# A change to a kernel

A Trainium2 kernel in raw Bass. Each change is traced through the code before it is run; then its result is given, and at the end why.

## The inputs

From the reference program:

~~~python
D_MODEL = 1024
BATCH = 1
SEQ = 512
DEPTH = 1
EPS = 1e-6
HG_HEADS = 8
HG_DK = 128
HG_DV = D_MODEL // HG_HEADS
HG_KW = HG_HEADS * HG_DK
HG_VW = HG_HEADS * HG_DV
HG_CHUNK = 32
CONV_WIDTH = D_MODEL
CONV_K = 31
IN_SIZES = (HG_KW, HG_KW, HG_VW, HG_VW, CONV_WIDTH, CONV_WIDTH, D_MODEL, D_MODEL)
IN_SPLITS = tuple(int(s) for s in np.cumsum(IN_SIZES)[:-1])
N_IN = sum(IN_SIZES)
PEER_HEADS = 8
PEER_NKEYS = 128
PEER_EXPERTS = PEER_NKEYS * PEER_NKEYS
PEER_DQ = 256
PEER_TOPK = 16
PEER_BLOCK = 128
DEPTH_2 = 2
N_MIXERS = 3
HEAD_DIM = 64
BLOCK = 128
D_FF = 4 * D_MODEL
A_HEADS = D_MODEL // HEAD_DIM
A_GROUPS = ((128, 1, 6), (512, 4, 5), (2048, 16, 5))
B_HEADS = D_MODEL // (2 * HEAD_DIM)
C_HEADS = D_MODEL // HEAD_DIM
C_KV_HEADS = 4
C_GROUP = C_HEADS // C_KV_HEADS
GRID_W = 64
ROPE_THETA = 10000.0
AXIS_ROPE_DIM = HEAD_DIM // 2
NUM_BUCKETS = 32
REL_MAX_DISTANCE = 1024
REL_BIAS_HEADS = A_HEADS
_drawn_inputs = setup_inputs
def setup_inputs(seed=0):
    out = dict(first_inputs(seed))
    for name, value in second_inputs(seed + 1).items():
        if name != "x":
            out[name + "_2"] = value
    return out
def setup_inputs(seed=0):
    import zlib
    import numpy as np
    out = dict(_drawn_inputs(seed))
    spreads = {}
    factors = {'ada_b': 2.876,
     'norm1_g': 6.731,
     'hg_norm_g': 8.0,
     'conv_b': 7.927,
     'conv_ln_g': 8.0,
     'conv_ln_b': 8.0,
     'norm2_g': 6.133,
     'norm_mix_g_2': 4.848,
     'norm_final_g_2': 8.237,
     'b_lambda_2': 4.903,
     'b_subln_g_2': 46.441,
     'norm_mlp_g_2': 3.424}
    for name, (base, spread) in spreads.items():
        noise = np.random.default_rng([zlib.crc32(name.encode()), seed]).standard_normal(out[name].shape)
        drawn = base * np.exp(spread * noise) if base else spread * noise
        out[name] = jnp.asarray(drawn.astype(out[name].dtype))
    for name, factor in factors.items():
        out[name] = (out[name] * factor).astype(out[name].dtype)
    return out
~~~

## The kernel

This version passes the check below. Parts that the changes do not touch are left out, as marked.

~~~python
from contextlib import ExitStack, contextmanager
import numpy as np
import concourse.bass as bass
from concourse import mybir
from concourse.alu_op_type import AluOpType as ALU
P = 128
T = 512
D = 1024
KT = D // P
TT = T // P
EPS = 1e-6
HEADS = 8
CONV_K = 31
LEVELS = (64, 32, 16, 8, 4, 2, 1)
PEER_HEADS, NKEYS, TOPK = 8, 128, 16
SLOTS = PEER_HEADS * TOPK
A_HEADS = 16
A_GROUPS = ((128, 1, 6), (512, 4, 5), (2048, 16, 5))
B_HEADS = 8
GROUPS = 16
PER_TILE = 7
LAMBDA_INIT = 0.8 - 0.6 * float(np.exp(-0.3))
NEG = -1.0e30
LOWEST = -3.0e38
# ... lines 25 to 35 stand in the diff
                  ("conv_b", 8), ("ln_g", 8), ("ln_b", 8), ("norm2", 8), ("final", 8), ("mix0", 8), ("mix1", 8),
                  ("mlp0", 8), ("mlp1", 8), ("final2", 8), ("subln", 1)):
    COLS[_name] = _n
    _n += _w
NCOLS = _n
RS_NORM = (0, 10, 11, 12, 13, 14, 23, 24)
RS_HEAD, RS_LN, RS_B = 1, 9, 15
SPLIT_NORM = {0: 0, 1: 1, 3: 2, 4: 3, 5: 4, 6: 5}
class Steps:
    def __init__(self, eng, sem):
        self.eng, self.sem, self.count, self.regs = eng, sem, 0, []
    def value(self):
        v = self.count
        for reg, per in self.regs:
            v = reg * per + v
        return v
    def mark(self, ins):
        ins.then_inc(self.sem, 1)
        self.count += 1
    def wait(self):
        self.eng.wait_ge(self.sem, self.value())
# ... lines 57 to 62 stand in the diff
        with self.eng.Fori(0, n) as i:
            self.regs.append((i, per))
            yield i
# ... lines 66 to 72 stand in the diff
    AX = mybir.AxisListType
    v_, s_, g_, t_ = nc.vector, nc.scalar, nc.gpsimd, nc.tensor
    ctx = ExitStack()
    with ctx:
# ... lines 77 to 83 left out
        def sem(name):
            return ctx.enter_context(nc.semaphore(name))
        ps = ctx.enter_context(nc.psum_tensor("ps", [P, 8, 512], F32))
        hT = sb("hT", [P, KT, T])
        BF16 = mybir.dt.bfloat16
        uT, uT_r = both("uT", [P, KT, T])
        ring, ring_r = both("ring", [P, RING, KT, P])
        high_w = sb("high_w", [P, RING, KT, P], F32R)
        sq, sq_r = both("sq", [P, KT, T])
        st = sb("st", [P, 4, T])
        ms, sr, rt, rstd = (st[:, n, :] for n in range(4))
        cc = sb("cc", [P, NCOLS])
        cst = sb("cst", [P, 2 * P])
        ones = sb("ones", [P, P])
        act_out = sb("act_out", [P, 1, T])
        rbs = sb("rbs", [35, 16])
        ada = sb("ada", [P, 48])
        small = sb("small", [P, 96])
# ... lines 102 to 107 left out
        sb("rest", [P, 27520 - 20000 - KT * T])
        ident, iota = cst[:, 0:P], cst[:, P:2 * P]
        def view(at, *shape):
            n = int(np.prod(shape))
            a = arena[:, at:at + n]
            if len(shape) == 1:
                return a
            names = "abcd"[:len(shape)]
            return a.rearrange("p (" + " ".join(names) + ") -> p " + " ".join(names),
                               **{names[k]: shape[k] for k in range(1, len(shape))})
        og, cv, sga, sgb = (view(4096 * n, KT, T) for n in range(4))
        og_r, cv_r, sga_r = parts[:3]
        at = 4096
# ... lines 121 to 127 stand in the diff
        lamt = view(25956, 64)
        qb = view(at, 2, T)
        kb = view(at + 1024, 2, T)
        vb = view(at + 2048, 2, TT, P)
        gb = view(at + 3072, 2, T)
# ... lines 133 to 145 left out
        sg = view(16384, 2, T)
        glu = view(16384 + 1024, T + 32)
        mu = view(16384 + 2048, T)
# ... lines 149 to 191 left out
        w_slot = [sem(f"w_slot{i}") for i in range(RING)]
        hi_ready, lo_ready = sem("hi_ready"), sem("lo_ready")
        gemm_done = sem("gemm_done")
        bank_free = [sem(f"bank_free{i}") for i in range(BANKS)]
        x_in, c_in, in_ready = sem("x_in"), sem("c_in"), sem("in_ready")
        dve_step, ones_set = sem("dve_step"), sem("ones_set")
# ... lines 198 to 203 stand in the diff
        f_ready, lf_ready, b_ready, ek_ready = sem("f_ready"), sem("lf_ready"), sem("b_ready"), sem("ek_ready")
        off_ready, off_done, soff_ready = sem("off_ready"), sem("off_done"), sem("soff_ready")
        d_ready, e_ready, x_ready = sem("d_ready"), sem("e_ready"), sem("x_ready")
        lvl_done, lvl_evac, v_free = sem("lvl_done"), sem("lvl_evac"), sem("v_free")
        o_copied, osq_ready, og_ready = sem("o_copied"), sem("osq_ready"), sem("og_ready")
        cv_ready, mean_done, xc_ready, cvn_ready, cvs_ready = (sem(n) for n in (
            "cv_ready", "mean_done", "xc_ready", "cvn_ready", "cvs_ready"))
        m_ready, lnsq_ready, upre = sem("m_ready"), sem("lnsq_ready"), sem("upre")
        shifted, x_high, warm = sem("shifted"), sem("x_high"), sem("warm")
        sc_done, sc_sb, ky_in = sem("sc_done"), sem("sc_sb"), sem("ky_in")
        gate_in, gate_exp, slot_ready, slot_tr = (sem(n) for n in (
            "gate_in", "gate_exp", "slot_ready", "slot_tr"))
        hot_ready, gmm_done, g_evac, g_out = (sem(n) for n in (
# ... lines 217 to 228 left out
        al_ready, alb_done, alb_sb = sem("al_ready"), sem("alb_done"), sem("alb_sb")
        bsq_ready = sem("bsq_ready")
        out_done, carried = sem("out_done"), sem("carried")
        block = ctx.enter_context(nc.Block())
        def col(name, k=0):
            return cc[:, COLS[name] + k:COLS[name] + k + 1]
        @block.sync
        def _(sp):
            for j in range(RING):
                sp.dma_start(ring[:, j], panels[j]).then_inc(w_slot[j], 16)
            with sp.Fori(0, 8 * Q_END // RING - 1) as i:
# ... lines 240 to 246 stand in the diff
        def _(pe):
            not_split = [8 * Q_HEADS]
            def start_panel(q8, j, split, unit=8):
                if unit == 4:
                    pe.wait_ge(lo_ready, q8 * 4 + (j + 1 - not_split[0]))
                    pe.wait_ge(bank_free[j], q8 * 1 + 0)
                    return
                if split:
                    pe.wait_ge(lo_ready, q8 * 8 + (j + 1 - not_split[0]))
                else:
                    pe.wait_ge(w_slot[j % RING], q8 * 32 + 16 * (j // RING + 1))
                if not (isinstance(q8, int) and q8 * 2 + j // BANKS == 0):
                    pe.wait_ge(bank_free[j % BANKS], q8 * 2 + j // BANKS)
            def panel(q8, j, x, n=T, unit=8, ready=None):
                split = isinstance(x, tuple)
                start_panel(q8, j, split, unit)
                out = ps[:, j % BANKS, 0:n]
                for k in range(KT):
                    if ready:
                        pe.wait_ge(ready[0], ready[1] + k + 1)
                    if split:
                        wh, wl = (w[:, j % RING, k, :] for w in (high_w, ring_r))
                        xh, xl = (part[:, k, :] for part in x)
                        t_.matmul(out, wh, xh, start=(k == 0), stop=False)
                        t_.matmul(out, wh, xl, start=False, stop=False)
                        last = t_.matmul(out, wl, xh, start=False, stop=(k == KT - 1))
                    else:
                        last = t_.matmul(out, ring[:, j % RING, k, :], x[:, k, 0:n], start=(k == 0), stop=(k == KT - 1))
                last.then_inc(gemm_done, 1)
            def panel_tok(q8, j, x):
                start_panel(q8, j, True)
                for tt in range(TT):
                    out = ps[:, j % BANKS, tt * P:(tt + 1) * P]
                    for k in range(KT):
# ... lines 281 to 284 left out
                        last = t_.matmul(out, xh, wl, start=False, stop=(k == KT - 1))
                last.then_inc(gemm_done, 1)
            def stat(idx, tiles, ready, at):
                if idx:
                    pe.wait_ge(rs_ms, idx)
                for k, tile in enumerate(tiles):
                    pe.wait_ge(ready, at + k + 1)
# ... lines 292 to 298 stand in the diff
                pe.wait_ge(sq_ready, KT * r + k + 1)
                ins = t_.matmul(ps[:, 4, :], ones[:], sq[:, k, :], start=(k == 0), stop=(k == KT - 1))
                if k == KT - 1:
                    ins.then_inc(stat_done, 1)
# ... lines 303 to 309 left out
            for tab in range(2):
                for half in range(2):
                    last = t_.matmul(ps[0:16, 4 + 2 * tab + half, :], rbs[:], ohs[:, tab, half * 512:half * 512 + 512],
                                     start=True, stop=True)
            last.then_inc(tab_done, 1)
# ... lines 315 to 325 stand in the diff
                pe.wait_ge(off_ready, h * 1 + 1)
                t_.matmul(ps[:, 5, 0:P], koff[:, 0, :], qoff[:, 0, :], start=True, stop=True)
                t_.matmul(ps[:, 5, P:2 * P], koff[:, 2, :], qoff[:, 3, :], start=True, stop=True).then_inc(off_done, 1)
                t_.matmul(ps[:, 6, 0:2 * P], koff[:, 3, :], qoff[:, 1:3, :], start=True, stop=True)
                t_.matmul(ps[:, 6, 2 * P:4 * P], koff[:, 1, :], qoff[:, 1:3, :], start=True, stop=True).then_inc(off_done, 1)
            def head_level(h, hh, n):
                bank = 7 if n % 2 == 0 else 5
# ... lines 333 to 338 left out
                for tt in range(TT):
# ... lines 340 to 343 left out
                    last = t_.matmul(ps[:, bank, tt * P:(tt + 1) * P], a, b, start=True, stop=True)
                last.then_inc(lvl_done, 1)
            PAIRS = {(0, 1): 0, (2, 3): 1, (0, 2): 2, (0, 3): 3, (1, 2): 4, (1, 3): 5}
            def head_pv(h, hh):
                pe.wait_ge(soff_ready, h * 2 + 2)
                pe.wait_ge(lvl_evac, h * 8 + 9)
                for j in range(TT):
                    for i in range(j + 1):
                        S = sd[:, hh, j, :] if i == j else soff[:, hh, PAIRS[i, j], :]
                        last = t_.matmul(ps[:, 6, j * P:(j + 1) * P], vb[:, hh, i, :], S, start=(i == 0), stop=(i == j))
                last.then_inc(v_free, 1)
            def head_stat(h):
                pe.wait_ge(rs_ms, h * 1 + RS_HEAD)
                pe.wait_ge(osq_ready, h * 1 + 1)
                t_.matmul(ps[:, 4, :], ones[:], osq[:], start=True, stop=True).then_inc(stat_done, 1)
            def head_gemm(q8, j0, n, ready=None):
                if n == 2:
# ... lines 361 to 381 stand in the diff
            for n in range(4):
                head_gemm(Q_HEADS, 0, n, None if n else normed(0))
# ... lines 384 to 400 stand in the diff
            gates_panel(Q_GATES, 1)
# ... lines 402 to 418 stand in the diff
            last.then_inc(mean_done, 1)
            for j in range(KT):
                if j == 4:
                    stat(RS_LN, [sq[:, k, :] for k in range(KT)], lnsq_ready, 0)
                panel(Q_WA, j, (uT_r, og_r), ready=None if j else (in_ready, 0))
            for j in range(KT):
                panel(Q_WB, j, (cvh, cv_r), ready=None if j else (in_ready, KT))
# ... lines 426 to 431 left out
            for b in range(BANKS):
                pe.wait_ge(bank_free[b], 2 * (Q_WQ + 2))
            pe.wait_ge(ky_in, 16)
            for hp in range(16):
                if hp >= 4:
                    pe.wait_ge(sc_sb, hp - 3)
                for tt in range(TT):
                    last = t_.matmul(ps[:, hp % 4, tt * P:(tt + 1) * P], qpeer[:, hp, tt * P:(tt + 1) * P], ky[:, hp, :],
# ... lines 440 to 442 left out
            for tt in range(TT):
# ... lines 444 to 447 left out
                for n in range(3):
                    last = t_.transpose(ps[:, 4, n * P:(n + 1) * P], slot[:, n, :], ident)
# ... lines 450 to 593 left out
        def _(act):
# ... lines 595 to 598 left out
            def taken(q8, j):
                act.wait_ge(gemm_done, q8 * 8 + (j + 1))
            def high(q8, j):
                if isinstance(q8, int) and 8 * q8 + j >= 8 * Q_END:
                    return
                act.wait_ge(w_slot[j % RING], q8 * 32 + 16 * (j // RING + 1))
                s_.activation(high_w[:, j % RING], ring[:, j % RING], ACT.Copy).then_inc(hi_ready, 1)
            def root(idx, n):
                s_.activation(small[:, 94:95], ones[:, 0:1], ACT.Sqrt).then_inc(warm, 1)
                act.wait_ge(warm, n + 1)
                act.wait_ge(rs_ms, idx + 1)
                s_.activation(sr[:], ms[:], ACT.Sqrt).then_inc(rs_sqrt, 1)
            def square(r, k):
                if k == 0:
                    if r:
                        act.wait_ge(stat_done, RS_NORM[r])
# ... lines 615 to 621 stand in the diff
            def last_before(r, q):
                for j in range(KT):
                    taken(q, j)
                    high(q, j + 3)
# ... lines 626 to 633 left out
            def high_x(r):
                n = KT * SPLIT_NORM[r]
                if r < 2:
                    for k in range(KT):
                        act.wait_ge(upre, n + k + 1)
                        s_.activation(sq[:, k, :], sq[:, k, :], ACT.Identity,
                                      bias=ada[:, 24 * r + k:24 * r + k + 1]).then_inc(shifted, 1)
                for k in range(KT):
# ... lines 642 to 645 left out
                    s_.activation(uT_r[:, k, :], sq[:, k, :], ACT.Copy).then_inc(x_high, 1)
            act.wait_ge(ones_set, 1)
            act.wait_ge(c_in, 16 * 6)
            s_.activation(small[:, 0:8], cc[:, COLS["c"]:COLS["c"] + 8], ACT.Silu).then_inc(silu_c, 1)
# ... lines 650 to 652 left out
            act.wait_ge(tab_sb, 4)
            act.dma_start(btab.rearrange("s h x -> h s x"), gtab).then_inc(tab_dram, 16)
# ... lines 655 to 665 stand in the diff
                taken(Q_HEADS, j)
                high(Q_HEADS, 4 + j)
# ... lines 668 to 671 left out
                act.wait_ge(o_copied, t * 1 + 2)
                s_.activation(osq[:], ob[:], ACT.Square).then_inc(osq_ready, 1)
# ... lines 674 to 679 stand in the diff
                act.wait_ge(f_ready, h * 1 + 1)
                act.wait_ge(og_ready, h * 1 + 1)
                s_.activation(eb[:], ps[:, 0, :], ACT.Exp, scale=-1.0).then_inc(bank_free[0], 1)
                taken(q8, j0 + 1)
                s_.activation(qb[:, hh, :], ps[:, 1, :], ACT.Copy).then_inc(bank_free[1], 1)
                taken(q8, j0 + 2)
# ... lines 686 to 694 stand in the diff
                s_.activation(eq[:, P:T], bb[:, P:T], ACT.Exp)
                for n in range(3):
                    s_.activation(ek[:, n * P:(n + 1) * P], bb[:, n * P:(n + 1) * P], ACT.Exp, scale=-1.0,
                                  bias=bb[:, n * P + P - 1:n * P + P])
                s_.activation(small[:, 40:42], bb[:, 2 * P - 1:3 * P:P], ACT.Exp).then_inc(ek_ready, 1)
                for n in range(7):
                    if n == 1 and before:
                        head_out(h + (-1))
                    if n == 2:
                        act.wait_ge(off_done, h * 2 + 1)
                        s_.activation(soff[:, hh, 0:2, :], ps[:, 5, 0:2 * P].rearrange("p (a b) -> p a b", a=2), ACT.Copy).then_inc(soff_ready, 1)
# ... lines 706 to 711 stand in the diff
                    s_.activation(db[:, n % 2, :], db[:, n % 2, :], ACT.Exp).then_inc(e_ready, 1)
                if ahead >= 2:
# ... lines 714 to 754 stand in the diff
                s_.activation(sq[:, k, :], cv[:, k, :], ACT.Square).then_inc(lnsq_ready, 1)
                if k in (3, 5, 7):
                    taken(Q_WA, (k - 3) // 2)
                    high(Q_WA, (k - 3) // 2 + 3)
# ... lines 759 to 997 left out
        def _(ve):
            S = Steps(ve, dve_step)
            def taken(q8, j):
                ve.wait_ge(gemm_done, q8 * 8 + (j + 1))
            def evacuated(q8, j):
                ve.wait_ge(bank_free[j % BANKS], q8 * 2 + (j // BANKS + 1))
# ... lines 1004 to 1012 left out
            def rsqrt(idx, width, bank=4):
                ve.wait_ge(stat_done, idx * 1 + 1)
                v_.tensor_scalar(ms[:], ps[:, bank, :], 1.0 / width, EPS, ALU.mult, ALU.add).then_inc(rs_ms, 1)
                newton(idx)
# ... lines 1017 to 1043 left out
            for n in range(2):
                S.done(v_.tensor_tensor_reduce(out=lamt[:], in0=lam[:, 2 * n, :], in1=lam[:, 2 * n + 1, :], scale=1.0, scalar=0.0,
                                               op0=ALU.mult, op1=ALU.add, accum_out=lamc[:, n:n + 1]))
            v_.tensor_scalar(subc[:], col("subln"), 1.0 - LAMBDA_INIT, None, ALU.mult).then_inc(lb_sem, 1)
            def gain_of(r):
# ... lines 1049 to 1057 stand in the diff
            def seg(x, L):
                y = x.rearrange("p (s w) -> p s w", w=2 * L)
                n = T // (2 * L)
                return y[:, :, 0:L], y[:, :, L:2 * L], y[:, :, L - 1:L].broadcast_to([P, n, L])
            def head_mean(t):
                ve.wait_ge(stat_done, t * 1 + (RS_HEAD + 1))
                v_.tensor_scalar(ms[:], ps[:, 4, :], 1.0 / P, EPS, ALU.mult, ALU.add).then_inc(rs_ms, 1)
            def head_gate(t, hh):
                newton(t + RS_HEAD)
                ve.wait_ge(o_copied, t * 1 + 2)
                S.done(v_.scalar_tensor_tensor(out=osc, in0=ob[:], scalar=cc[:, t + COLS["hgn"]:t + COLS["hgn"] + 1] if isinstance(t, int)
                                               else cc[:, bass.ds(t * 1 + COLS["hgn"], 1)], in1=rstd[:],
# ... lines 1070 to 1076 stand in the diff
                S.done(v_.reciprocal(fb[:], eb[:]))
                v_.tensor_scalar(fb[:], fb[:], small[:, bass.ds(h * 1 + 16, 1)], small[:, bass.ds(h * 1 + 8, 1)],
                                 ALU.mult, ALU.add).then_inc(f_ready, 1)
                ve.wait_ge(f_ready, h * 1 + 2)
                S.done(v_.tensor_scalar(kb[:, hh, :], fb[:], -1.0, 1.0, ALU.mult, ALU.add))
                ve.wait_ge(lf_ready, h * 1 + 1)
                for n in range(TT):
                    ins = v_.tensor_tensor_scan(out=bb[:, n * P:(n + 1) * P], data0=ones[:], data1=lf[:, n * P:(n + 1) * P],
                                                initial=0.0, op0=ALU.mult, op1=ALU.add)
                ins.then_inc(b_ready, 1)
                ve.wait_ge(b_ready, h * 1 + 1)
                def differences(n):
                    l, r, m = seg(bb, LEVELS[n])
                    dl, dr, _ = seg(db[:, n % 2, :], LEVELS[n])
# ... lines 1091 to 1096 stand in the diff
                S.mark(v_.tensor_tensor(qoff[:, 0:2, :], q[:, P:3 * P].rearrange("p (a b) -> p a b", a=2), eq[:, P:3 * P].rearrange("p (a b) -> p a b", a=2), ALU.mult))
                S.mark(v_.tensor_tensor(qoff[:, 3, :], q[:, 3 * P:], eq[:, 3 * P:], ALU.mult))
                S.done(v_.tensor_tensor(koff[:, 0:3, :], k[:, 0:3 * P].rearrange("p (a b) -> p a b", a=3), ek[:, 0:3 * P].rearrange("p (a b) -> p a b", a=3), ALU.mult))
                v_.tensor_scalar(qoff[:, 2, :], qoff[:, 3, :], small[:, 41:42], None, ALU.mult)
                v_.tensor_scalar(koff[:, 3, :], koff[:, 0, :], small[:, 40:41], None, ALU.mult).then_inc(off_ready, 1)
                for n in range(7):
# ... lines 1103 to 1112 left out
                    ql, qr, _ = seg(q, LEVELS[n])
                    kl, kr, _ = seg(k, LEVELS[n])
# ... lines 1115 to 1120 stand in the diff
                    if n:
                        ve.wait_ge(lvl_evac, h * 8 + (n + 1))
                    bank = 7 if n % 2 == 0 else 5
# ... lines 1124 to 1161 stand in the diff
            S.done(v_.tensor_scalar(mu[:], ps[:, 5, :], 1.0 / D, None, ALU.mult))
            for k in range(KT):
                v_.tensor_tensor(cv[:, k, :], cv[:, k, :], mu[:], ALU.subtract).then_inc(xc_ready, 1)
            for j in range(4):
                taken(Q_WA, j)
                v_.tensor_tensor(sga[:, j, :], sga[:, j, :], ps[:, j % BANKS, :], ALU.mult).then_inc(bank_free[j % BANKS], 1)
            rsqrt(RS_LN, D)
            for k in range(KT):
                v_.scalar_tensor_tensor(out=cv[:, k, :], in0=cv[:, k, :], scalar=col("ln_g", k), in1=rstd[:],
                                        op0=ALU.mult, op1=ALU.mult).then_inc(cvn_ready, 1)
                if k % 2:
                    j = 4 + k // 2
                    taken(Q_WA, j)
                    v_.tensor_tensor(sga[:, j, :], sga[:, j, :], ps[:, j % BANKS, :], ALU.mult).then_inc(bank_free[j % BANKS], 1)
            for k in range(KT):
                ve.wait_ge(cvs_ready, k + 1)
                split_to(cvh[:, k, :], cv_r[:, k, :], cv[:, k, :]).then_inc(in_ready, 1)
# ... lines 1179 to 1184 left out
            def residual(q8, j, gain=None):
                taken(q8, j)
                if gain is not None:
                    ins = v_.scalar_tensor_tensor(out=hT[:, j, :], in0=ps[:, j % BANKS, :], scalar=ada[:, gain + j:gain + j + 1],
                                                  in1=hT[:, j, :], op0=ALU.mult, op1=ALU.add)
                else:
                    ins = v_.tensor_tensor(hT[:, j, :], ps[:, j % BANKS, :], hT[:, j, :], ALU.add)
# ... lines 1192 to 1392 left out
            norm(6, lambda k: col("mlp1", k))
            hidden(2, Q_MLP_B, 4)
            norm(7, lambda k: col("final2", k))
        @block.gpsimd
# ... lines 1397 to 1402 stand in the diff
                po.sem_inc(s, 16)
            with po.Fori(0, N_SPLIT // RING) as i:
                for j in range(RING):
                    po.wait_ge(hi_ready, i * RING + (j + 1))
                    g_.tensor_tensor(ring_r[:, j], ring[:, j], high_w[:, j], ALU.subtract).then_inc(lo_ready, 1)
def lay_out(inputs):
    f = {k: np.asarray(v) for k, v in inputs.items()}
    def pan(w):
        K, N = w.shape
        return w.reshape(K // D, KT, P, N // P, P).transpose(0, 3, 2, 1, 4)
    def hidden(up, down, groups):
        up = up.reshape(groups, 8, P, KT, P)
        out = [up[0]]
        for g in range(groups):
            if g + 1 < groups:
# ... lines 1418 to 1430 stand in the diff
    seq += [*up, *down]
    for s, (qkv, wo) in enumerate((("a_w_qkv_2", "a_w_o_2"), ("b_w_qkv_2", "b_w_o_2"))):
        seq += [pan(f[qkv][0])[0], pan(f[wo][0])[0]]
        seq += hidden(pan(f["mlp_w_in_2"][s])[0], pan(f["mlp_w_out_2"][s]), 4)
    panels = np.concatenate(seq, 0)
# ... lines 1436 to 1439 left out
    cols = np.concatenate([
# ... lines 1441 to 1444 left out
    consts = np.concatenate([np.eye(P, dtype=np.float32), np.tile(np.arange(P, dtype=np.float32), (P, 1))], 1)
    s_, t_ = np.arange(P)[:, None], np.arange(P)[None, :]
    masks = [((s_ // (2 * L) == t_ // (2 * L)) & (s_ % (2 * L) < L) & (t_ % (2 * L) >= L)) for L in LEVELS] + [s_ == t_]
    lmask = np.stack(masks, 1).astype(np.uint32)
    keysT = f["peer_keys"][0].reshape(16, NKEYS, P).transpose(2, 0, 1)
    rel = np.arange(1024) - 511
# ... lines 1451 to 1454 left out
    oh = np.zeros((35, 2, 1024), np.float32)
# ... lines 1456 to 1458 left out
    for g, (win, dil, nh) in enumerate(A_GROUPS):
        side = win // (2 * dil)
        oh[32 + g, 0] = np.where((n <= side * dil) & (n % dil == 0), 0.0, NEG)
        member[g, h0:h0 + nh] = 1.0
        h0 += nh
    return {
# ... lines 1465 to 1470 stand in the diff
    from concourse.bass_utils import run_bass_kernel_spmd
    nc = bacc.Bacc("TRN2", target_bir_lowering=False, num_devices=1)
    arrays, args = {}, []
    for name, a in lay_out(inputs).items():
        arrays[name] = np.ascontiguousarray(a)
        args.append(nc.dram_tensor(name, a.shape, mybir.dt.from_np(a.dtype), kind="ExternalInput").ap())
    F32 = mybir.dt.float32
    outT = nc.dram_tensor("outT", [P, KT, T], F32, kind="ExternalOutput").ap()
    gdram = nc.dram_tensor("gdram", [TT, NKEYS, P, P], F32, kind="Internal").ap()
    btab = nc.dram_tensor("btab", [2, A_HEADS, 1024], F32, kind="Internal").ap()
    strips_dram = nc.dram_tensor("strips_dram", [2 * A_HEADS, P, STRIP], F32, kind="Internal").ap()
    adram = nc.dram_tensor("adram", [8 * GROUPS, P, T], F32, kind="Internal").ap()
# ... lines 1483 to 1486 left out
~~~

## The check

Each version is built for the chip and then run in the instruction-level simulator with its race detector on. The run must end, and the outputs must be finite and agree with the reference within bounds. A version can fail by a data race, a semaphore race, a deadlock, NaN or inf, wrong values, a read of memory that it has not written, or a refusal by the build. The simulator fills memory that was never written with NaN and refuses most reads of bytes that still belong to an earlier tile.

## Change 1, to the kernel above

~~~diff
--- before.py
+++ after.py
@@ -25,11 +25,10 @@
 STRIP = T + (TT - 1) * P
 RING = 4
 BANKS = 4
-Q_ADA1, Q_HEADS, Q_GATES, Q_WA, Q_WB, Q_WOUT, Q_WQ, Q_PEER = 0, 2, 6, 14, 15, 16, 17, 19
-Q_QKV_A, Q_WO_A, Q_MLP_A = 51, 54, 55
-Q_QKV_B, Q_WO_B, Q_MLP_B, Q_END = 63, 66, 67, 75
-WHOLE = 8 * (Q_WA - Q_GATES)
-N_SPLIT = 8 * (Q_END - Q_HEADS) - WHOLE
+Q_ADA1, Q_HEADS, Q_GATES, Q_WA, Q_WB, Q_WOUT, Q_WQ, Q_PEER = 0, 2, 6, 10, 11, 12, 13, 15
+Q_QKV_A, Q_WO_A, Q_MLP_A = 47, 50, 51
+Q_QKV_B, Q_WO_B, Q_MLP_B, Q_END = 59, 62, 63, 71
+N_SPLIT = 8 * (Q_END - Q_HEADS)
 COLS = {}
 _n = 0
 for _name, _w in (("c", 8), ("ada_b", 48), ("norm1", 8), ("lb0", 8), ("lb1", 8), ("hgn", 8), ("conv_w", 8 * CONV_K),
@@ -57,6 +56,11 @@
     def done(self, ins):
         self.mark(ins)
         self.wait()
+    def wait_but_last(self):
+        v = self.count - 1
+        for reg, per in self.regs:
+            v = reg * per + v
+        self.eng.wait_ge(self.sem, v)
     @contextmanager
     def loop(self, n, per):
         at = self.count
@@ -66,7 +70,7 @@
             self.regs.pop()
         assert self.count - at == per, (self.count - at, per)
         self.count = at + n * per
-def build(nc, panels, xT, cols, consts, lmask, keysT, oh, rel, blam, outT, gdram, adram, btab, strips_dram):
+def build(nc, panels, xT, cols, consts, lmask, keysT, oh, rel, blam, ada_rest, outT, gdram, adram, btab, strips_dram):
     F32 = mybir.dt.float32
     U32 = mybir.dt.uint32
     ACT = mybir.ActivationFunctionType
@@ -121,7 +125,10 @@
         ohs = arena[0:35, 20000:22048].rearrange("p (a b) -> p a b", a=2)
         gtab = arena[0:16, 23000:25048].rearrange("p (a b) -> p a b", a=2)
         lm = arena[:, 18944:19968].bitcast(U32).rearrange("p (a b) -> p a b", a=8)
-        osc = view(25100, T)
+        osc = view(25120, T)
+        ada_front = view(4096, 2, 1024)
+        ada_in_buf = [view(24096, 1, 1024), view(26020, 1, 1024)]
+        ada_sum = [sq[:, 7, :], act_out[:, 0, :]]
         ulo = part_x
         cvh = part_x
         lam = view(25700, 4, 64)
@@ -198,6 +205,8 @@
         sq_ready, u_ready = sem("sq_ready"), sem("u_ready")
         stat_done, rs_ms, rs_sqrt = sem("stat_done"), sem("rs_ms"), sem("rs_sqrt")
         silu_c = sem("silu_c")
+        ada_in = [sem(f"ada_in{i}") for i in range(2)]
+        ada_used, ada_done, ada_evac = sem("ada_used"), sem("ada_done"), sem("ada_evac")
         strips_out = sem("strips_out")
         tab_done, tab_sb, tab_dram = sem("tab_done"), sem("tab_sb"), sem("tab_dram")
         lb_sem = sem("lb_sem")
@@ -240,7 +249,7 @@
                 for j in range(RING):
                     sp.wait_ge(gemm_done, i * RING + (j + 1))
                     sp.dma_start(ring[:, j], panels[i * RING + (RING + j)]).then_inc(w_slot[j], 16)
-            sp.wait_ge(u_ready, 72)
+            sp.wait_ge(u_ready, 64)
             sp.dma_start(outT, sq[:]).then_inc(out_done, 16)
             sp.wait_ge(out_done, 16)
         @block.tensor
@@ -292,7 +301,7 @@
                     last = t_.matmul(ps[:, 4, :], ones[:], tile, start=(k == 0), stop=(k == len(tiles) - 1))
                 last.then_inc(stat_done, 1)
             def normed(r):
-                return u_ready, KT * (r + (1 if r else 0))
+                return u_ready, KT * r
             def square_sum(r, k):
                 if k == 0 and r:
                     pe.wait_ge(rs_ms, RS_NORM[r])
@@ -315,11 +324,18 @@
             pe.wait_ge(tab_sb, 1)
             pe.wait_ge(ones_set, 1)
             stat(0, [sq[:, k, :] for k in range(KT)], sq_ready, 0)
-            pe.wait_ge(silu_c, 1)
-            cvec = small[:, 0:8].unsqueeze(2)
-            for j in range(16):
-                panel(j // 8, j % 8, cvec, 1)
             pe.wait_ge(tab_sb, 4)
+            def ada_columns(bank, sums):
+                for o in range(8):
+                    last = t_.matmul(ps[:, bank, o:o + 1], sums(o), ones[:, 0:1], start=True, stop=True)
+                last.then_inc(ada_done, 1)
+            for s in range(2):
+                pe.wait_ge(gemm_done, 8 * s + 8)
+                ada_columns(5 + s, lambda o: ada_front[:, s, o * P:(o + 1) * P])
+            def ada_set(h):
+                pe.wait_ge(ada_used, h * 4)
+                pe.wait_ge(rs_ms, h * 1 + (RS_HEAD - 1))
+                ada_columns(4, lambda o: ada_sum[o // 4][:, (o % 4) * P:(o % 4 + 1) * P])
             def head_off(h):
                 pe.wait_ge(lvl_evac, h * 8 + 1)
                 pe.wait_ge(o_copied, h * 1 + 1)
@@ -361,21 +377,22 @@
                     panel_tok(q8, j0 + 2, (uT_r, ulo))
                 else:
                     panel(q8, j0 + n, (uT_r, ulo), ready=ready)
-            def head_step(h, hh, q8n, jn, nxt=True, before=True):
-                if nxt:
-                    head_gemm(q8n, jn, 0)
-                    head_gemm(q8n, jn, 1)
+            def head_step(h, hh, q8n, jn, before=True, adas=None):
+                if hh == 0 and before:
+                    ada_set(h)
+                head_gemm(q8n, jn, 0)
+                head_gemm(q8n, jn, 1)
                 head_off(h)
                 head_level(h, hh, 0)
+                if hh == 0 and before:
+                    pe.wait_ge(ada_evac, adas)
                 if before:
                     head_stat(h - 1 if isinstance(h, int) else h + (-1))
                 head_level(h, hh, 1)
-                if nxt:
-                    head_gemm(q8n, jn, 2)
+                head_gemm(q8n, jn, 2)
                 for n in (2, 3, 4):
                     head_level(h, hh, n)
-                if nxt:
-                    head_gemm(q8n, jn, 3)
+                head_gemm(q8n, jn, 3)
                 for n in (5, 6, 7):
                     head_level(h, hh, n)
                 head_pv(h, hh)
@@ -384,17 +401,13 @@
             head_step(0, 0, Q_HEADS, 4, before=False)
             with pe.Fori(0, HEADS // 2 - 1) as i:
                 head_step(i * 2 + 1, 1, i + (Q_HEADS + 1), 0)
-                head_step(i * 2 + 2, 0, i + (Q_HEADS + 1), 4)
+                head_step(i * 2 + 2, 0, i + (Q_HEADS + 1), 4, adas=i * 1 + 3)
             def gates_panel(q8, j):
-                if j in (0, 1, 3, 5):
-                    panel(q8, j, uT)
-                else:
-                    panel(q8, j, cvec, 1)
+                panel(q8, j, (uT_r, ulo))
             head_off(7)
             head_level(7, 1, 0)
             head_stat(6)
             head_level(7, 1, 1)
-            pe.wait_ge(u_ready, 2 * KT)
             gates_panel(Q_GATES, 0)
             for n in (2, 3, 4):
                 head_level(7, 1, n)
@@ -402,17 +415,18 @@
             for n in (5, 6, 7):
                 head_level(7, 1, n)
             head_pv(7, 1)
+            ada_set(8)
             gates_panel(Q_GATES, 2)
             gates_panel(Q_GATES, 3)
+            pe.wait_ge(ada_evac, 6)
             head_stat(7)
-            not_split[0] += WHOLE
-            with pe.Fori(0, KT - 1) as i:
+            with pe.Fori(0, KT // 2 - 1) as i:
                 for j in range(4, 8):
                     gates_panel(i + Q_GATES, j)
                 for j in range(4):
                     gates_panel(i + (Q_GATES + 1), j)
             for j in range(4, 8):
-                gates_panel(Q_GATES + KT - 1, j)
+                gates_panel(Q_GATES + KT // 2 - 1, j)
             for k in range(KT):
                 pe.wait_ge(cv_ready, k + 1)
                 last = t_.matmul(ps[:, 5, :], ones[:], cv[:, k, :], start=(k == 0), stop=(k == KT - 1))
@@ -615,7 +629,7 @@
                     else:
                         act.wait_ge(x_in, 16)
                 if r == 3:
-                    act.wait_ge(u_ready, KT * 3 + k + 1)
+                    act.wait_ge(u_ready, KT * 2 + k + 1)
                 elif r:
                     act.wait_ge(bank_free[k % BANKS], 2 * LAST[r] + k // BANKS + 1)
                 s_.activation(sq[:, k, :], hT[:, k, :], ACT.Square).then_inc(sq_ready, 1)
@@ -655,11 +669,8 @@
             act.wait_ge(lb_sem, 1)
             s_.activation(lbt[:, 0:16], lbt[:, 0:16], ACT.Exp).then_inc(lb_sem, 1)
             norm(0)
-            for n in range(16):
-                taken(n // 8, n % 8)
-                s_.activation(ada[:, n:n + 1], ps[:, n % BANKS, 0:1], ACT.Identity, bias=col("ada_b", n)).then_inc(bank_free[n % BANKS], 1)
-                if n >= 13:
-                    high(Q_HEADS, n - 13)
+            for j in range(3):
+                high(Q_HEADS, j)
             high_x(0)
             high(Q_HEADS, 3)
             for j in range(2):
@@ -674,6 +685,11 @@
             def head_root(t):
                 act.wait_ge(rs_ms, t * 1 + (RS_HEAD + 1))
                 s_.activation(sr[:], ms[:], ACT.Sqrt).then_inc(rs_sqrt, 1)
+            def ada_load(h, n):
+                if not (isinstance(h, int) and h * 4 + n < 2):
+                    act.wait_ge(ada_used, h * 4 + (n - 1))
+                at = ada_rest[4 * h + n:4 * h + n + 1] if isinstance(h, int) else ada_rest[bass.ds(h * 4 + n, 1)]
+                act.dma_start(ada_in_buf[n % 2], at.rearrange("n p t -> p n t")).then_inc(ada_in[n % 2], 16)
             def head(h, hh, q8, ahead, before=True):
                 j0 = 4 * hh
                 taken(q8, j0)
@@ -686,9 +702,8 @@
                 s_.activation(vb[:, hh], ps[:, 2, :].rearrange("p (a b) -> p a b", a=TT), ACT.Copy).then_inc(bank_free[2], 1)
                 taken(q8, j0 + 3)
                 s_.activation(gb[:, hh, :], ps[:, 3, :], ACT.Silu).then_inc(bank_free[3], 1)
-                if ahead >= 1:
-                    for j in (2, 3):
-                        high(q8, j0 + 4 + j)
+                for j in (2, 3)[:ahead]:
+                    high(q8, j0 + 4 + j)
                 act.wait_ge(f_ready, h * 1 + 2)
                 s_.activation(lf[:], fb[:], ACT.Ln).then_inc(lf_ready, 1)
                 act.wait_ge(b_ready, h * 1 + 1)
@@ -706,6 +721,9 @@
                     if n == 3:
                         act.wait_ge(off_done, h * 2 + 2)
                         s_.activation(soff[:, hh, 2:6, :], ps[:, 6, :].rearrange("p (a b) -> p a b", a=4), ACT.Copy).then_inc(soff_ready, 1)
+                    if n == 3:
+                        ada_load(h, 2)
+                        ada_load(h, 3)
                     if n == 4 and before:
                         head_root(h + (-1))
                     act.wait_ge(d_ready, h * 7 + (n + 1))
@@ -714,41 +732,43 @@
                     for j in (0, 1):
                         taken(q8, j0 + 4 + j)
                         high(q8, j0 + 8 + j)
+                if not (isinstance(h, int) and h == HEADS - 1):
+                    ada_load(h, 4)
+                    ada_load(h, 5)
             def make_strips(c):
                 act.dma_start(strips_dram[8 * c:8 * c + 8],
                               bass.AP(tensor=btab.tensor, offset=8 * 1024 * c + P - 1, ap=[[1024, 8], [-1, P], [1, STRIP]]))\
                    .then_inc(strips_out, 16)
-            head(0, 0, Q_HEADS, 3, before=False)
             act.wait_ge(tab_dram, 16)
+            ada_load(0, 0)
+            ada_load(0, 1)
+            head(0, 0, Q_HEADS, 2, before=False)
             make_strips(0)
             with act.Fori(0, HEADS // 2 - 2) as i:
                 head(i * 2 + 1, 1, i + Q_HEADS, 2)
                 head(i * 2 + 2, 0, i + (Q_HEADS + 1), 2)
             head(5, 1, Q_HEADS + 2, 2)
             make_strips(1)
-            head(6, 0, Q_HEADS + 3, 1)
+            head(6, 0, Q_HEADS + 3, 2)
             make_strips(2)
-            head(7, 1, Q_HEADS + 3, 0)
+            head(7, 1, Q_HEADS + 3, 1)
             make_strips(3)
             head_out(7)
             head_root(7)
-            with act.Fori(0, KT) as i:
+            with act.Fori(0, KT // 2) as i:
                 q8 = i + Q_GATES
-                taken(q8, 0)
-                act.wait_ge(bank_free[1], q8 * 2)
-                s_.activation(sg[:, 0, :], ps[:, 0, :], ACT.Sigmoid).then_inc(bank_free[0], 1)
-                n = 0
-                for j in range(2, 8):
-                    taken(q8, j)
-                    if j in (3, 5):
-                        dst = sga if j == 3 else sgb
-                        s_.activation(dst[:, bass.ds(i, 1), :], ps[:, j % BANKS, :], ACT.Sigmoid).then_inc(bank_free[j % BANKS], 1)
-                    else:
-                        s_.activation(ada[:, bass.ds(i * 4 + (16 + n), 1)], ps[:, j % BANKS, 0:1], ACT.Identity,
-                                      bias=cc[:, bass.ds(i * 4 + (COLS["ada_b"] + 16 + n), 1)]).then_inc(bank_free[j % BANKS], 1)
-                        n += 1
-            for j in range(3):
-                high(Q_WA, j)
+                for par in range(2):
+                    j0 = 4 * par
+                    taken(q8, j0)
+                    act.wait_ge(bank_free[1], q8 * 2 + par)
+                    s_.activation(sg[:, 0, :], ps[:, 0, :], ACT.Sigmoid).then_inc(bank_free[0], 1)
+                    high(q8, j0 + 3)
+                    taken(q8, j0 + 1)
+                    high(q8, j0 + 4)
+                    for j, dst in ((2, sga), (3, sgb)):
+                        taken(q8, j0 + j)
+                        s_.activation(dst[:, bass.ds(i * 2 + par, 1), :], ps[:, j, :], ACT.Sigmoid).then_inc(bank_free[j], 1)
+                        high(q8, j0 + j + 3)
             act.wait_ge(stat_done, RS_LN)
             for k in range(KT):
                 act.wait_ge(xc_ready, k + 1)
@@ -1049,9 +1069,30 @@
                 name = "norm1" if r == 0 else "norm2"
                 S.done(v_.tensor_scalar(small[:, 48:56], ada[:, 24 * r + 8:24 * r + 16], 1.0, None, ALU.add))
                 S.done(v_.tensor_tensor(small[:, 24 + 8 * r:32 + 8 * r], small[:, 48:56], cc[:, COLS[name]:COLS[name] + 8], ALU.mult))
-            rsqrt(0, D)
-            for j in range(4):
-                evacuated(1, 4 + j)
+            def ada_bias(first):
+                return cc[:, COLS["ada_b"] + first:COLS["ada_b"] + first + 8] if isinstance(first, int) \
+                    else cc[:, bass.ds(first + COLS["ada_b"], 8)]
+            def ada_out(nth, bank):
+                ve.wait_ge(ada_done, nth * 1 + 1)
+                to = ada[:, 8 * nth:8 * nth + 8] if isinstance(nth, int) else ada[:, bass.ds(nth * 8, 8)]
+                v_.tensor_tensor(to, ps[:, bank, 0:8], ada_bias(nth * 8), ALU.add).then_inc(ada_evac, 1)
+            ve.wait_ge(silu_c, 1)
+            for n in range(16):
+                s, k = n // 8, n % 8
+                ve.wait_ge(w_slot[n % RING], 16 * (n // RING + 1))
+                rows = ring[:, n % RING].rearrange("p a b -> p (a b)")
+                if k == 0:
+                    ins = v_.tensor_scalar(ada_front[:, s, :], rows, small[:, 0:1], None, ALU.mult)
+                else:
+                    ve.wait_ge(gemm_done, n)
+                    ins = v_.scalar_tensor_tensor(out=ada_front[:, s, :], in0=rows, scalar=small[:, k:k + 1], in1=ada_front[:, s, :],
+                                                  op0=ALU.mult, op1=ALU.add)
+                ins.then_inc(gemm_done, 1)
+                if n == 11:
+                    rsqrt(0, D)
+            for s in range(2):
+                ada_out(s, 5 + s)
+            ve.wait_ge(ada_evac, 2)
             gain_of(0)
             ve.wait_ge(tab_dram, 16)
             norm(0, lambda k: small[:, 24 + k:25 + k])
@@ -1070,7 +1111,20 @@
                                                op0=ALU.mult, op1=ALU.mult))
                 to = og[:, t:t + 1, :] if isinstance(t, int) else og[:, bass.ds(t, 1), :]
                 v_.tensor_tensor(to, osc.unsqueeze(1), gb[:, hh, :].unsqueeze(1), ALU.mult).then_inc(og_ready, 1)
-            def head(h, hh, q8, before=True):
+            def ada_add(h, hh, n):
+                ve.wait_ge(ada_in[n % 2], h * 32 + 16 * (n // 2 + 1))
+                k = 4 * hh + n
+                for half in range(2):
+                    part = ada_in_buf[n % 2][:, 0, T * half:T * half + T]
+                    if k == 0:
+                        ins = v_.tensor_scalar(ada_sum[half], part, small[:, 0:1], None, ALU.mult)
+                    else:
+                        if half == 0:
+                            ve.wait_ge(ada_used, h * 4 + n)
+                        ins = v_.scalar_tensor_tensor(out=ada_sum[half], in0=part, scalar=small[:, k:k + 1], in1=ada_sum[half],
+                                                      op0=ALU.mult, op1=ALU.add)
+                ins.then_inc(ada_used, 1)
+            def head(h, hh, q8, before=True, sets=None):
                 j0 = 4 * hh
                 evacuated(q8, j0)
                 S.done(v_.tensor_scalar(eb[:], eb[:], 1.0, None, ALU.add))
@@ -1091,6 +1145,10 @@
                     v_.tensor_tensor(dl, m, l, ALU.subtract)
                     v_.tensor_tensor(dr, r, m, ALU.subtract).then_inc(d_ready, 1)
                 differences(0)
+                if hh == 0 and before:
+                    ada_out(sets, 4)
+                for n in range(2):
+                    ada_add(h, hh, n)
                 ve.wait_ge(ek_ready, h * 1 + 1)
                 evacuated(q8, j0 + 1)
                 q, k = qb[:, hh, :], kb[:, hh, :]
@@ -1115,6 +1173,9 @@
                     xl, xr, _ = seg(sq[:, n, :], LEVELS[n])
                     v_.tensor_tensor(xl, dl, kl, ALU.mult)
                     v_.tensor_tensor(xr, dr, qr, ALU.mult).then_inc(x_ready, 1)
+                    if n == 4:
+                        for c in (2, 3):
+                            ada_add(h, hh, c)
                 ve.wait_ge(v_free, h * 1 + 1)
                 for n in range(8):
                     ve.wait_ge(lvl_done, h * 8 + (n + 1))
@@ -1124,38 +1185,44 @@
                     carry_waits()
                     v_.copy_predicated(sd[:, hh], lm[:, n, :].unsqueeze(1).broadcast_to([P, TT, P]),
                                        ps[:, bank, :].rearrange("p (a b) -> p a b", a=TT)).then_inc(lvl_evac, 1)
+            ve.wait_ge(u_ready, KT)
             head(0, 0, Q_HEADS, before=False)
             with S.loop(HEADS // 2 - 2, 24) as i:
                 head(i * 2 + 1, 1, i + Q_HEADS)
-                head(i * 2 + 2, 0, i + (Q_HEADS + 1))
+                head(i * 2 + 2, 0, i + (Q_HEADS + 1), sets=i + 2)
             head(5, 1, Q_HEADS + 2)
-            head(6, 0, Q_HEADS + 3)
-            taken(Q_HEADS + 3, 7)
-            for k in range(KT):
-                v_.tensor_tensor(uT[:, k, :], uT_r[:, k, :], ulo[:, k, :], ALU.add).then_inc(u_ready, 1)
+            head(6, 0, Q_HEADS + 3, sets=4)
             head(7, 1, Q_HEADS + 3)
+            ada_out(5, 4)
             head_mean(7)
             head_gate(7, 1)
             PAD = CONV_K - 1
             S.done(v_.memset(glu[:, 0:PAD], 0.0))
-            with S.loop(KT, CONV_K - 1) as i:
+            with S.loop(KT // 2, 2 * CONV_K) as i:
                 q8 = i + Q_GATES
-                taken(q8, 1)
-                evacuated(q8, 0)
-                v_.tensor_tensor(glu[:, PAD:PAD + T], ps[:, 1, :], sg[:, 0, :], ALU.mult).then_inc(bank_free[1], 1)
-                ve.wait_ge(bank_free[1], q8 * 2 + 1)
-                c = cv[:, bass.ds(i, 1), :]
-                def tap(n):
-                    return cc[:, bass.ds(i * CONV_K + (COLS["conv_w"] + n), 1)]
-                S.done(v_.tensor_scalar(c, glu[:, 0:T].unsqueeze(1), tap(0), cc[:, bass.ds(i * 1 + COLS["conv_b"], 1)], ALU.mult, ALU.add))
-                for n in range(1, CONV_K):
-                    ins = v_.scalar_tensor_tensor(out=c, in0=glu[:, n:n + T].unsqueeze(1), scalar=tap(n), in1=c, op0=ALU.mult, op1=ALU.add)
-                    if n < CONV_K - 1:
-                        S.done(ins)
-                    else:
-                        ins.then_inc(cv_ready, 1)
-                        ve.wait_ge(cv_ready, i * 1 + 1)
-            taken(Q_GATES + 7, 7)
+                for par in range(2):
+                    j0 = 4 * par
+                    k1 = i * 2 + par
+                    taken(q8, j0 + 1)
+                    evacuated(q8, j0)
+                    v_.tensor_tensor(glu[:, PAD:PAD + T], ps[:, 1, :], sg[:, 0, :], ALU.mult).then_inc(bank_free[1], 1)
+                    ve.wait_ge(bank_free[1], q8 * 2 + (par + 1))
+                    def tap(n):
+                        return cc[:, bass.ds(k1 * CONV_K + (COLS["conv_w"] + n), 1)]
+                    acc = [ps[:, 5, :], ps[:, 7, :]]
+                    S.mark(v_.tensor_scalar(acc[0], glu[:, 0:T], tap(0), cc[:, bass.ds(k1 * 1 + COLS["conv_b"], 1)], ALU.mult, ALU.add))
+                    S.mark(v_.tensor_scalar(acc[1], glu[:, 1:1 + T], tap(1), None, ALU.mult))
+                    for n in range(2, CONV_K):
+                        S.wait_but_last()
+                        if n < CONV_K - 1:
+                            S.mark(v_.scalar_tensor_tensor(out=acc[n % 2], in0=glu[:, n:n + T], scalar=tap(n), in1=acc[n % 2],
+                                                           op0=ALU.mult, op1=ALU.add))
+                    c = cv[:, bass.ds(k1, 1), :]
+                    S.done(v_.scalar_tensor_tensor(out=c, in0=glu[:, PAD:PAD + T].unsqueeze(1), scalar=tap(PAD), in1=ps[:, 5:6, :],
+                                                   op0=ALU.mult, op1=ALU.add))
+                    v_.tensor_tensor(c, c, ps[:, 7:8, :], ALU.add).then_inc(cv_ready, 1)
+                    ve.wait_ge(cv_ready, k1 * 1 + 1)
+            taken(Q_GATES + 3, 7)
             for k in range(KT):
                 split_to(uT_r[:, k, :], og_r[:, k, :], og[:, k, :]).then_inc(in_ready, 1)
             ve.wait_ge(mean_done, 1)
@@ -1397,6 +1464,8 @@
         def _(po):
             for s in (v_free, og_ready, gmm_done, g_evac, att[0]["pt_ready"], att[1]["pt_ready"], att[0]["o_ready"]):
                 po.sem_inc(s, 2)
+            for s in bank_free:
+                po.sem_inc(s, 4)
             for s in (f_ready, lvl_evac, o_copied, att[1]["o_ready"]):
                 po.sem_inc(s, 1)
             for s in (g_out, a_out):
@@ -1418,13 +1487,12 @@
                 out.append(up[g + 1])
             out.append(down[g])
         return out
-    ada = pan(f["ada_w"][0])[0]
+    ada = np.asarray(f["ada_w"][0]).reshape(KT, P, 6, 1024).transpose(2, 0, 1, 3).reshape(48, P, 1024)
     z = pan(f["w_in"][0])[0].reshape(8, 8, P, KT, P)
     zq, zf, zi, zg, zca, zcb, zga, zgb = z
-    seq = [ada[0:16]]
+    seq = [ada[0:16].reshape(16, P, KT, P)]
     seq.append(np.stack([zf, zq, zi, zg], 1).reshape(32, P, KT, P))
-    rest = ada[16:48].reshape(8, 4, P, KT, P)
-    seq.append(np.stack([zcb, zca, rest[:, 0], zga, rest[:, 1], zgb, rest[:, 2], rest[:, 3]], 1).reshape(64, P, KT, P))
+    seq.append(np.stack([zcb, zca, zga, zgb], 1).reshape(32, P, KT, P))
     seq += [pan(f["w_a"][0])[0], pan(f["w_b"][0])[0], pan(f["w_out"][0])[0], pan(f["peer_wq"][0])[0]]
     up = f["peer_u"][0].reshape(NKEYS, P, KT, P).transpose(0, 3, 2, 1)
     up, down = (w.reshape(16, 8, P, KT, P) for w in (up, pan(f["peer_v"][0])))
@@ -1465,6 +1533,7 @@
         "panels": panels, "xT": f["x"][0].T.reshape(KT, P, T).transpose(1, 0, 2), "cols": cols, "consts": consts,
         "lmask": lmask, "keysT": keysT, "oh": oh, "rel": np.concatenate([f["rel_bias_2"], member], 0),
         "blam": np.broadcast_to(f["b_lambda_2"].reshape(1, 4, 64), (P, 4, 64)),
+        "ada_rest": ada[16:48],
     }
 def kernel(**inputs):
     import concourse.bacc as bacc
~~~

### Trace

1. Hunks, in order.
   - Constants: the gates shrink from 8 to 4 groups of 8, and `N_SPLIT` becomes 8*69 = 552.
   - `wait_but_last` is added, and `ada_rest` becomes an input.
   - Views: `osc` moves to 25120; `ada_front` is at 4096; the load buffers are at 24096 and 26020; `ada_sum` is `sq[:, 7]` and `act_out`.
   - Semaphores `ada_in`, `ada_used`, `ada_done`, `ada_evac` are added, and the `u_ready` targets drop by 8.
   - PE: `ada_columns` uses banks 5, 6 and then 4; the gates use the split operands.
   - ACT: `ada_load` is added, the `high` schedule moves, and the gates loop takes two channel tiles per trip.
   - DVE: the front product is accumulated, `ada_add` and `ada_out` are added, and the convolution accumulates in banks 5 and 7.
   - Pool adds 4 to each `bank_free`. The host layout changes.

2. Is the front product the same matrix product? The host array has index 8*s + k, row p, 1024 columns of set s. DVE scales by `small[:, k:k+1]`, which is silu of c[128k+p], and sums over k. `ada_columns` uses 128 columns as stationary and `ones[:, 0:1]` as moving, so output row m of column o sums over p. That is ada column 8s+o, and the bias slice matches it. The values agree.

3. `gemm_done` now has two producers. DVE gives 1..16. PE waits for 8 and then 16 before any head panel, so PE's increments start at 17. For n=1 DVE waits for 1 before reading `ada_front[:, 0]`; n=8 starts the other half; n=15 waits for 15. The ring reload for panel 4 waits for `gemm_done` 1, which follows the read. No mixed increment can satisfy a wait.

4. `rsqrt(0, D)` sits at n=11. It needs `stat_done` 1 from PE, and PE issues `stat(0, ...)` before it waits for `gemm_done` 8. ACT issues `silu_c` before `norm(0)`, so its root can answer. No cycle exists among the printed lines.

5. The removed evacuations gave each of banks 0..3 four increments. Pool's `sem_inc(s, 4)` replaces them: the first head panel waits for 2*2+0 = 4, and `evacuated(2, 0)` waits for 5, which needs Pool's 4 and ACT's one. The front banks 5 and 6 follow `tab_sb` 4. They are rewritten only after `off_ready`, which DVE raises after both `ada_out` reads.

6. Ordering of `ada` reads: `gain_of(0)` follows `ada_evac` 2. ACT's bias in `high_x(0)` follows `upre`, raised later by DVE. Set 5 is followed by PE's `ada_evac` 6, then `head_stat(7)`, then DVE's `stat_done`, which orders the later residual reads.

7. Streaming loads. Head h adds n=0..3, raising `ada_used` to 4h+4. Load 2 waits for 4h+1 and load 3 for 4h+2; load 4 waits for 4h+3, when buffer 0 has been read. For h=0 the waits are 1, 2, 3, 4; for h=6, 25 to 28. Head 7 loads only 2 and 3, so the panels are 0..31. The add waits are 32h+16 and 32h+32 per parity, with one transfer in flight per semaphore. That meets the Trainium skill's DMA rule of one semaphore for each in-flight slot.

8. Could the loads deadlock? ACT's load 2 at n=3 needs DVE's add 0. At an even head that add follows `ada_out`, which needs `ada_set(h)` on PE. PE waits there for `ada_used` 4h and `rs_ms` h, both completed by DVE in head h-1. DVE's add 2 at n=4 waits on a load issued before ACT's `d_ready` wait for n=3. The chain moves forward.

9. Bank 4: at h=2, `rs_ms` 2 says head 0's mean was read. PE writes columns 0..7, then waits for `ada_evac` 3 (i=0, adas=3) before `head_stat(1)`. At h=6 the value is 5; the final wait is 6. `ada_out` takes sets 2, 3, 4, 5. All counts meet their producer.

10. `ada_sum`: the level products take `sq` rows 0..6, so row 7 is free after `u_ready` KT, a wait that was added. At k=0 the overwrite follows `ada_done`; at k=4 (h=1, n=0) DVE waits for `ada_used` 4. PE's reads precede each reuse.

11. Addresses: 24096..25120 overlaps the `gtab` end at 25048, but ACT waits for `tab_dram` 16 before `ada_load(0, 0)`. `osc` ends at 25632, under `lam` at 25700; `lamt` ends at 26020, and the second buffer ends at 27044, below 27520. Other views in lines 133-145 are left out. `ada_front` 4096..6144 overlaps `qb` and `kb`, first written after a head GEMM that PE issues behind its `ada_columns`.

12. `high` sequence: head 6 makes offsets 6, 7, 8, 9; head 7 makes offset 10, the third gates panel. The gates loop gives 3..10 each trip and the last reaches `Q_WA` 2, after which the code resumes at 3. In the gates loop each high(j+3) follows taken(j), so the panel j-1 whose slot it replaces is consumed. Pool has 138 trips of 4.

13. Gates: host order is cb, ca, ga, gb per tile, on banks 0, 1, 2, 3. At i=0, par=0 ACT waits for `bank_free[1]` 12; DVE raises it to 13, and par=1 waits for 13 before rewriting `sg`. Operands `uT_r` and `ulo` stay intact until DVE's `taken(Q_GATES + 3, 7)`.
   - ACT now writes `sgb[:, 0]` after panel 3; formerly the write followed the `glu` product. Does it meet bytes that DVE's `head_gate(7, 1)` still reads from `ob`? The `ob` address is left out, so no fault can be shown.

14. Convolution: per tile marks are 2+28+1 = 31, per trip 62 = 2*31. Before tap 2 DVE waits for one of two marks, so acc[0] has landed; at the n=30 pass it waits for 29 of 30, which covers tap 28. `S.done` then covers tap 29 before bank 7 is read. Each instruction has at most one PSUM tensor input and fp32 output, legal for VectorE per the Trainium skill's PSUM page. PE next writes bank 5 after `cv_ready` 8. Head 7's level reads were made earlier by DVE itself.

15. `u_ready`: the eight extra increments are gone, the final target is 8*8 = 64, and r=3 waits for 16+k+1, norm 2's increments. These agree.

16. Forecast: no printed line yields a fault. The riskiest new access is the in-flight double accumulation in PSUM, closed by `self.eng.wait_ge(self.sem, v)` with count minus one. The residual doubt is the unseen placement of `ob` and of views above 26020. A pass is expected.

Verdict before the run: it passes the check (chance of passing: 80 in 100).

### Result

The version deadlocked.

~~~text
DeadlockException: Deadlock detected!
simulate(): machine quiescent with 13 timeline(s) still parked — deadlock:
  Core 0: DVE waits for PE, PE waits for PL, PL waits for ACT, ACT waits for DVE.
  The program has branches, so an instruction said to be still to come may never run.
  Core 0: DVE is stuck at I-16678 (TensorScalarPtr, kernel.py:1105): stat_done (Sem118) is 8 and must be >= 9. PE I-1380 (Matmult, kernel.py:374) would add 1, but comes 26 instructions after I-1352, where PE is stuck; 12 more instructions would add to it.
  Core 0: PE is stuck at I-1352 (EventSemaphore, just before kernel.py:279): lo_ready (Sem105) is 35 and must be >= 36. PL I-20929 (TensorTensor, kernel.py:1476
~~~

## Trying a fix

DVE's line reports `stat_done` at 8 of 9, the wait in `head_mean(7)`. PE's line reports `lo_ready` at 35 of 36; the message is cut in Pool's part. In `start_panel`, 6*8 + (3+1-16) is 36, so PE stands at `gates_panel(Q_GATES, 3)`, ahead of `head_stat(7)`. Head 7, called with `ahead` 1, makes only `high(q8, 10)`, the 35th half. Half 36 is `high(q8, j0 + 3)` in ACT's gates loop, after `head_root(7)`, which waits for `rs_ms` 9. DVE raises that in `head_mean(7)`, after the awaited `stat_done` 9. The change made gates panels split without changing PE's order. A repair must issue `head_stat(7)` before panel 3. Swapping them on PE leaves the `high` sequence, its resumption at `Q_WA` 3 and every count alone; an earlier `high` would shift them. Panels 0, 1 and 2 need only halves 33 to 35.

~~~diff
--- before.py
+++ after.py
@@ -418,7 +418,7 @@
             ada_set(8)
             gates_panel(Q_GATES, 2)
-            gates_panel(Q_GATES, 3)
             pe.wait_ge(ada_evac, 6)
             head_stat(7)
+            gates_panel(Q_GATES, 3)
             with pe.Fori(0, KT // 2 - 1) as i:
                 for j in range(4, 8):
~~~

`head_stat(7)` now needs only `ada_evac` 6, `rs_ms` 8 and `osq_ready` 8, none of which depends on panel 3. It frees DVE, then ACT's root, then the loop's first `high`. Panel order and counts stay unchanged. The main doubt is a hidden race: ACT's first write to `sgb` no longer follows DVE's `glu` product, while DVE may still read `ob`, whose address is left out. Left-out views above 26020 add a smaller doubt. Chance of passing: 74 in 100.

The patched version failed with a data race.

~~~text
PsumBankConflict: PSUM bank conflict (core 0): PE WRITE(ps) and the earlier DVE WRITE(ps) both use PSUM bank 5, partitions 0-31, and nothing orders them: the earlier instruction is DVE instruction #803 and engine PE is only synchronized with DVE instructions through #780. Two engines may not access one 2048-byte PSUM bank within the same 32-partition quadrant at the same time, reads included and whether or not their bytes overlap (here partitions 0-127 on DVE and 0-127 on PE): the bank is one single-ported RAM per partition and the hardware does not arbitrate. On trn2 the NEFF runs to completion and NRT reports TRAINIUM_NC_ERROR_TYPE_PSUM_COLLISION (NRT_EXEC_COMPLETED_WITH_ERR, code 1004), a colliding read can return corrupted data and a colliding Activation or DVE write is mostly dropped; measured for every pairing of a PE write, an Activation read or write and a DVE read or write in one block, clean across quadrants and across banks. Order the two with a semaphore wait, or put them on different banks. (neuron-cc's scheduler fences such pairs, in a pass concourse does not run; Tile 
~~~

### A second try, on top of the first

The deadlock is gone; this race lay behind it. DVE instruction 803 and a PE write share bank 5, with PE synchronised only through 780; the message is cut after this. Change 1 made DVE write bank 5 as `acc[0]`. PE next writes it in the mean product after the gates loop, whose first pass waits for `cv_ready` at `k + 1`, which is 1, not 8 as step 14 has it. PE's last ordering behind DVE before that is `bank_free[1]`: the last tile's panel 5 needs only tile 6's `glu` product. So `out` for k=0 can start while DVE convolves tiles 6 and 7. The per-tile wait sufficed when the taps lay in `cv`. A repair can hold the first mean matmul until all eight convolutions end. Bank 7 has no PE write in that loop, and DVE reads bank 5 as `mu` only after `mean_done`.

~~~diff
--- before.py
+++ after.py
@@ -429,5 +429,5 @@
                 gates_panel(Q_GATES + KT // 2 - 1, j)
             for k in range(KT):
-                pe.wait_ge(cv_ready, k + 1)
+                pe.wait_ge(cv_ready, KT)
                 last = t_.matmul(ps[:, 5, :], ones[:], cv[:, k, :], start=(k == 0), stop=(k == KT - 1))
             last.then_inc(mean_done, 1)
~~~

The eighth `cv_ready` follows DVE's last reads of banks 5 and 7, and the earlier accumulations by its own waits, so no DVE access to bank 5 remains when PE starts. DVE needs only panels PE issued before and ACT's sigmoid, so no cycle arises, and no count changes. The run had got past head 7 and the feared `ob` overlap. Left-out later phases and final values remain, mostly unchanged by the change apart from counts. Chance of passing: 83 in 100.

The patched version passed the check.

The pass confirms both patches together; the first message moving on to the mean bears out the first alone, though the patched version was not run on a chip. They cure both faults. The mean gives up its per-tile overlap with the convolutions; a bank the taps do not use, for the product and for the read into `mu`, could keep it. The first try's "A repair must issue `head_stat(7)` before panel 3" is too strong: half 36 issued on ACT ahead of `head_root(7)`, and left out of the gates loop's first trip, would also break the cycle. In the second cause, "`out` for k=0" should be `ps[:, 5, :]`.

## Why change 1 failed

An increment that stands behind a wait in an in-order stream cannot serve a consumer that the wait depends on. Before the change, panel 51 was `panel(q8, j, uT)`, which waits on `w_slot` and needs no high part. A chip would hang too, since no increment can arrive.

The second rule is the Trainium skill's PSUM page: two engines may not use one bank in the same quadrant unordered.

The trace in hindsight. Step 12 had the deciding fact, "head 7 makes offset 10, the third gates panel. The gates loop gives 3..10", but checked only slot reuse and the counts. It did not place panel 3's high part after `head_root(7)`, nor its use before PE's `head_stat(7)`. Step 8 tested cycles around the streaming loads and not the tail. Step 4's "No cycle exists among the printed lines" holds for the front that it walks, not for the whole kernel.

Step 14 is false: "PE next writes bank 5 after `cv_ready` 8". The line is `pe.wait_ge(cv_ready, k + 1)`, and the bank's next write is at k = 0. The second run showed this once the deadlock was gone. Step 16's "no printed line yields a fault" is false for both reasons.

To carry over. When a consumer comes to need an operand that another engine prepares, find where that preparation is issued, and walk the waits ahead of it: none may depend on the consumer or on what stands behind it in its own stream. When an accumulator moves into PSUM, check the waits ahead of the first access that any other engine next makes to the bank, not only those ahead of its last.
